# A change to a kernel

A Trainium2 kernel in raw Bass. Each change is traced through the code before it is run; then its result is given, and at the end why.

## The inputs

From the reference program:

~~~python
D_MODEL = 1024
BATCH = 1
SEQ = 256
DEPTH = 2
FOX_HEADS = 4
FOX_HEAD_DIM = 64
MOBA_HEADS = 4
MOBA_HEAD_DIM = 64
MOBA_BLOCK = 256
MOBA_TOPK = 3
MOBA_Q_CHUNK = 32
MLA_HEADS = 8
MLA_NOPE_DIM = 64
MLA_ROPE_DIM = 32
MLA_V_DIM = 64
MLA_Q_RANK = 256
MLA_KV_RANK = 128
ROPE_THETA = 10000.0
T5_BUCKETS = 32
T5_MAX_DISTANCE = 128
Q_BLOCK = 128
D_FF = -(-8 * D_MODEL // (3 * 256)) * 256
RMS_EPS = 1e-6
FOX_W = FOX_HEADS * FOX_HEAD_DIM
MOBA_W = MOBA_HEADS * MOBA_HEAD_DIM
MLA_W = MLA_HEADS * MLA_V_DIM
MIX_WIDTH = FOX_W + MOBA_W + MLA_W
IN_SIZES = (FOX_W, FOX_W, FOX_W, FOX_HEADS, MOBA_W, MOBA_W, MOBA_W, MLA_Q_RANK, MLA_KV_RANK, MLA_ROPE_DIM)
IN_WIDTH = 3 * FOX_W + FOX_HEADS + 3 * MOBA_W + MLA_Q_RANK + MLA_KV_RANK + MLA_ROPE_DIM
DEPTH_2 = 4
CHUNK = 64
N_MIXERS = 3
NORM_EPS = 1e-6
N_SUBLAYER_NORMS = 6
HG_EXPAND = 128
HG_HEADS = D_MODEL // HG_EXPAND
HG_F_DIM = HG_HEADS * HG_EXPAND
HG_V_DIM = D_MODEL // HG_HEADS
HG_BLOCK = 16
HG_MID = HG_BLOCK // 2
def setup_inputs(seed=0):
    out = dict(first_inputs(seed))
    for name, value in second_inputs(seed + 1).items():
        if name != "x":
            out[name + "_2"] = value
    return out
def setup_inputs(seed=0):
    import zlib
    import numpy as np
    out = dict(_drawn_inputs(seed))
    spreads = {}
    factors = {}
    for name, (base, spread) in spreads.items():
        noise = np.random.default_rng([zlib.crc32(name.encode()), seed]).standard_normal(out[name].shape)
        drawn = base * np.exp(spread * noise) if base else spread * noise
        out[name] = __import__('jax').numpy.asarray(drawn.astype(out[name].dtype))
    for name, factor in factors.items():
        out[name] = (out[name] * factor).astype(out[name].dtype)
    return out
~~~

## The kernel

This version passes the check below. Parts that the changes do not touch are left out, as marked.

~~~python
from contextlib import ExitStack, contextmanager
import numpy as np
import concourse.bass as bass
from concourse import mybir
F32 = mybir.dt.float32
F32R = mybir.dt.float32r
U32 = mybir.dt.uint32
ALU = mybir.AluOpType
ACT = mybir.ActivationFunctionType
AXX = mybir.AxisListType.X
P = 128
S = 256
NT = S // P
D = 1024
KD = D // P
# ... lines 16 to 19 left out
UNIT = 2080
RING = 3
EPS = 1e-6
NEG = -1e30
BIG = 3e38
HD = 64
IN_W = 1956
FOX_Q, FOX_K, FOX_V, MOBA_Q, MOBA_K, MOBA_V, C_Q, C_KV = 0, 256, 512, 772, 1028, 1284, 1540, 1796
ROPE = 32
# ... lines 29 to 32 left out
ADA_W = 2 * D
T5_W = 384
# ... lines 35 to 55 left out
def constants():
# ... lines 57 to 65 left out
    half = ROPE // 2
# ... lines 67 to 73 left out
    bucket = np.where(n < 16, n, np.minimum(large, 31))
# ... lines 75 to 88 left out
class Steps:
# ... lines 90 to 94 left out
    def step(self, name, sem=None, by=1):
        sem = sem or self.own
        key = sem.name
        self.count[key] = self.count.get(key, 0) + by
        if name:
            self.table[name] = (sem, self.count[key], tuple(i for i, _, _ in self.loops))
        return by
    def alias(self, other, name):
        self.table[other] = self.table[name]
    def sem_of(self, name):
        return self.table[name][0] if name in self.table else self.own
    def at(self, name, back=0):
        if name not in self.table:
            return 1
        sem, value, where = self.table[name]
        mine = {i: reg for i, reg, _ in self.loops}
        for i in where:
            if i not in mine:
                value += (self.trips[i] - 1) * self.per.get((i, sem.name), 0)
        if back:
            value -= back * self.per.get((self.loops[-1][0], sem.name), 0)
        for i in where:
            if i in mine:
                value = mine[i] * self.per.get((i, sem.name), 0) + value
        return value
    def units(self, value, which, ring=None):
        for i, reg, units in self.loops:
            value = reg * (16 * units[which] // ring if ring else units[which]) + value
        return value
# ... lines 124 to 129 left out
        before, r, n = dict(self.count), self.r, self.n
# ... lines 131 to 140 left out
def program(nc, A, out, table, per, trips):
    ctx = ExitStack()
    with ctx:
        def sb(name, shape, dt=F32):
            return ctx.enter_context(nc.sbuf_tensor(name, shape, dt))
        x = sb("x", [P, NT, D])
        xn = sb("xn", [P, NT, D])
        tmp = sb("tmp", [P, D])
        junk = sb("junk", [P, D], mybir.dt.bfloat16)
        raw = [sb(f"raw{i}", [P, UNIT]) for i in range(RING)]
# ... lines 151 to 154 left out
        a_hi = sb("a_hi", [P, 3, S], F32R)
        a_lo = sb("a_lo", [P, 3, S], F32R)
        ident = sb("ident", [P, P])
        ones = sb("ones", [P, P])
        stat = sb("stat", [P, 4, 8])
# ... lines 160 to 166 stand in the diff
            n = int(np.prod(shape))
            v = M[:, at[0]:at[0] + n]
            at[0] += n
            assert at[0] <= M.shape[1], at[0]
            names = "abcd"[:len(shape)]
            if len(shape) == 1:
                return v
            return v.rearrange(f"p ({' '.join(names)}) -> p {' '.join(names)}", **dict(zip(names[1:], shape[1:])))
# ... lines 175 to 181 stand in the diff
        B = [b[:, :] for b in B]
        def sem(name):
            return ctx.enter_context(nc.semaphore(name))
        tensor_step, scalar_step = sem("tensor_step"), sem("scalar_step")
        vector_step, gpsimd_step = sem("vector_step"), sem("gpsimd_step")
        unit_loaded = [sem(f"unit_loaded{i}") for i in range(RING)]
        job_loaded = [sem(f"job_loaded{i}") for i in range(RING)]
        job_summed = sem("job_summed")
# ... lines 190 to 196 stand in the diff
        nobody_waits = sem("nobody_waits")
        def steps(eng, own, start=()):
            return Steps(eng, own, nobody_waits, table, per, trips, start)
        skew = nc.dram_tensor("skew", (4, P * (T5_W + 1)), F32, kind="Internal").ap()
# ... lines 201 to 203 left out
        acc = m([ADA_W])
        tri = m([NT, S])
        causal = m([S])
        cs = m([2, NT, ROPE // 2])
        bforget = m([4])
        t5_bias = m([4, S])
        qf, kf, qm, km = m([4, S]), m([4, S]), m([2, S]), m([4, S])
        vfm = m([NT, 512])
        lat = m([NT, 420])
# ... lines 213 to 226 stand in the diff
        osb = xn
        at[0] = 0
# ... lines 229 to 245 left out
        at[0] = 0
# ... lines 247 to 256 left out
        lamrow = m([4, HD])
        lam2 = m([16])
        diff_row = m([S])
        do = xn
        at[0] = 0
        counts = m([4, S])
# ... lines 263 to 269 stand in the diff
            return w[r0:r0 + k * P, :].rearrange("(k p) n -> p k n", p=P)
        hgrn_units = [(g * D + c * CH) for c in range(4) for g in ((1, 0, 2, 3) if c else (2, 3, 1, 0))]
        def gains(p):
            if p[0] in "MF":
                a, b = {"M": (C_MIXA, C_MIXB), "F": (C_FFNA, C_FFNB)}[p[0]]
# ... lines 275 to 308 left out
        def _(sp):
# ... lines 310 to 319 left out
            def ada_unit(l, third, k):
                load(A["w_ada"][l][k * P:k * P + P, third * ADA_W:third * ADA_W + ADA_W], 1)
                st.n -= 1
# ... lines 323 to 326 left out
            def ffn(p, wgu, wdn):
                def jobs(place):
                    for n, (what, i) in enumerate(jobs_of(p).get(place, ()), job_number(p, place, 0) or 0):
# ... lines 330 to 334 left out
                        if what == "gate":
                            c = 2 * ADA_W + D
                            src = A["w_ada"][int(p[1])][2 * i * P:2 * i * P + 2 * P, c:c + D].rearrange("(k p) n -> p k n", p=P)
                            sp.dma_start(shape3(job_raw[slot], 2), src).then_inc(job_loaded[slot], 16)
                        else:
                            src = A["w_ada"][1][i * P:i * P + P, what * ADA_W:what * ADA_W + ADA_W]
# ... lines 341 to 367 left out
                    down(NCH - 2)
                down(NCH - 1)
# ... lines 370 to 377 stand in the diff
                           "q_f": cols(w_in, FOX_Q, CH), "k_f": cols(w_in, FOX_K, CH), "q_m": cols(w_in, MOBA_Q, CH),
                           "k_m": cols(w_in, MOBA_K, CH), "v_m": cols(w_in, MOBA_V, CH), "uq": wrows(A["w_uq"][l], 0, 2)}
                for e in MIX_LOADS[l]:
                    if e[0] == "m":
                        ada_unit(l, 1, int(e[1:]))
# ... lines 383 to 386 left out
                        load(w_ukv[:, c * 512:c * 512 + 512], 1)
                    elif e[:3] == "out":
# ... lines 389 to 394 stand in the diff
                if i % 3 == 0:
                    for c in hgrn_units:
                        load(cols(A["hgrn_w_in_2"][i // 3], c, CH))
                    out_rows(A["hgrn_w_out_2"][i // 3])
# ... lines 399 to 413 left out
        def _(pe):
# ... lines 415 to 518 left out
            def whole_input(p):
                for t in range(NT):
                    transposes(p, xn, t)
# ... lines 522 to 616 left out
            def mixer1(l):
# ... lines 618 to 622 left out
                def at(e):
                    st.r = first + MIX_LOADS[l].index(e)
# ... lines 625 to 630 left out
                for t in range(NT):
                    pe.wait_ge(vector_step, st.at(f"{p}.latn{t}"))
                    for k in range(3):
                        mm = pe.transpose(B[4 + (k // 2)][:, (k % 2) * S + t * P:(k % 2) * S + t * P + P],
                                          lat[:, t, k * P:k * P + P], ident[:, :])
                mm.then_inc(tensor_step, st.step(f"{p}.latT"))
                stationary_half(B[0], q_f, 1, f"{p}.q_f")
                pe.wait_ge(scalar_step, st.at(f"{p}.v_f.ev"))
                pe.wait_ge(vector_step, st.at(f"{p}.latT.h"))
                at("uq")
# ... lines 641 to 646 stand in the diff
                pe.wait_ge(scalar_step, st.at(f"{p}.q_f.ev"))
                at("ukv0")
                moving([[(B[0], 512)], [(B[4], 512)]], f"{p}.ukv0", 512, a_hi[:, 2:3, :], a_lo[:, 2:3, :], 1, 512)
# ... lines 650 to 778 left out
                pe.wait_ge(unit_split, st.at(f"{p}.acc2"))
# ... lines 780 to 787 left out
                pe.wait_ge(vector_step, st.at(f"{p}.ada2"))
            def sum_rows(name, src, banks):
# ... lines 790 to 798 stand in the diff
                    if c:
                        pe.wait_ge(st.sem_of(f"{p}.{e}{c - 1}.ev"), st.at(f"{p}.{e}{c - 1}.ev"))
# ... lines 801 to 805 left out
                def scores(c):
# ... lines 807 to 814 left out
                    for h in range(2):
                        for t in range(NT):
                            ts = slice(t * P, t * P + P)
# ... lines 818 to 827 left out
                    for i in range(4):
                        h, t = divmod(i, NT)
                        half = slice(i * P // 2, i * P // 2 + P // 2)
# ... lines 831 to 895 left out
            def diff(p):
                units = {}
                def half(e, c):
# ... lines 899 to 988 left out
            def pooling(p):
# ... lines 990 to 993 left out
                for g in POOL_ORDER:
# ... lines 995 to 1000 left out
                    if g != POOL_ORDER[-1]:
                        mm.then_inc(tensor_step, st.step(f"{p}o.tr{g}"))
                g = POOL_ORDER[-1]
                mm.then_inc(unit_multiplied, st.step(f"{p}o.tr{g}", unit_multiplied))
                for n in (0, 2):
                    pair = POOL_ORDER[n:n + 2]
                    into_y_pair(p, [f"{p}.out{v}" for v in pair],
# ... lines 1008 to 1014 stand in the diff
                mm.then_inc(tensor_step, st.step("t5.rows"))
            def columns(name, n, b, src):
# ... lines 1017 to 1042 stand in the diff
                    pe.wait_ge(vector_step, st.at("F0.post"))
                    pe.wait_ge(job_summed, st.at("M1.acc0"))
                    sum_columns("M1.cols0", acc_next, B[3])
# ... lines 1046 to 1051 left out
            pe.wait_ge(vector_step, st.at("M1.ada0"))
            mixer1(1)
            ffn("F1", gate_of_last)
            pe.wait_ge(vector_step, st.at("F1.post"))
# ... lines 1056 to 1060 left out
        def _(act):
# ... lines 1062 to 1068 left out
            def copy(out, in_, scale=1.0):
                return act.activation(out, in_, ACT.Copy, scale=scale)
# ... lines 1071 to 1103 left out
            def by_token(out, bank):
                for t in range(NT):
                    mm = act.activation(out[:, t, :], bank[:, t * CH:t * CH + CH], ACT.Identity, scale=stat[:, 2, t:t + 1])
                return mm
            def move_inverse(p, out, bank):
                act.wait_ge(tensor_step, st.at(f"{p}.inverse"))
                copy(out, bank[:, 0:S]).then_inc(scalar_step, st.step(f"{p}.inverse.ev"))
            def to_h(p, t, a=None, b=None):
# ... lines 1112 to 1117 stand in the diff
                                           scale=a(k), bias=b(k) if b else 0.0)
                    i.then_inc(scalar_step, st.step(f"{p}.hh{t}.{g}"))
            def ffn(p, lead, after=lambda c: None):
                def move_low(p, tag, which, banks):
                    for c in range(2):
                        mm = copy(low_part[:, c * S:c * S + S], B[banks[c]][:, S:2 * S])
                    mm.then_inc(scalar_step, st.step(f"{p}.{tag}.{which}_low"))
# ... lines 1125 to 1184 left out
            def mixer1(l):
# ... lines 1186 to 1213 left out
                for k in range(3):
                    i = act.activation(a_hi[:, k, :], B[4 + k // 2][:, (k % 2) * S:(k % 2) * S + S], ACT.Copy,
                                       scale=col[:, C_QLAT + k:C_QLAT + k + 1])
# ... lines 1217 to 1375 left out
            def diff(p):
# ... lines 1377 to 1386 left out
                def exponentials(j):
# ... lines 1388 to 1391 left out
                    for i in (2 * j, 2 * j + 1):
                        mm = act.activation(dp[:, i % 4, 0:w], dss[:, i % 4, 0:w], ACT.Exp, scale=-1.0,
                                            bias=dstat[:, 0, i:i + 1], accum_out=dstat[:, 1, i:i + 1])
# ... lines 1395 to 1401 left out
                def to_out(u):
# ... lines 1403 to 1405 left out
                    act.activation(o_hi[u], shape3(B[(7, 7, 0, 1)[u]], 2), ACT.Identity,
                                   scale=col[:, C_SUBS:C_SUBS + 1]).then_inc(scalar_step, st.step(f"{p}.ohh{u}"))
# ... lines 1408 to 1435 left out
            def pooling(p):
# ... lines 1437 to 1439 left out
                for u in POOL_ORDER:
                    hi(KD * CH)
                    act.wait_ge(unit_multiplied, st.at(f"{p}.p{u}"))
                    copy(pu[:, 2 * u:2 * u + 2, :], shape3(B[u], 2)).then_inc(scalar_step, st.step(f"{p}.p{u}.ev"))
# ... lines 1444 to 1447 left out
                for g in POOL_ORDER:
                    act.wait_ge(st.sem_of(f"{p}o.tr{g}"), st.at(f"{p}o.tr{g}"))
                    for k in (2 * g, 2 * g + 1):
                        i = act.activation(h_hi[:, k, :], B[g][:, (k % 2) * S:(k % 2) * S + S], ACT.Identity,
                                           scale=col[:, C_PSCALE + k:C_PSCALE + k + 1])
# ... lines 1453 to 1504 stand in the diff
            boundary("M0", "F0", "M0.x", LEAD)
            ffn("F0", LEAD, between_chunks)
            act.wait_ge(vector_step, st.at("M1.ada0"))
            boundary("F0", "M1", "F0.x", LEAD)
# ... lines 1509 to 1522 left out
        def _(dve):
# ... lines 1524 to 1533 left out
            def ts(o, i, a, b, op0=ALU.mult, op1=ALU.add):
                return dve.tensor_scalar(o, i, a, b, op0, op1) if b is not None else \
                    dve.tensor_scalar(o, i, a, None, op0)
            def tt(o, a, b, op):
                return dve.tensor_tensor(o, a, b, op)
            def spread(row, parts, k=2):
                return row[parts, :].unsqueeze(1).to_broadcast([parts.stop - parts.start, k, S])
            def pre(p, t):
                dve.wait_ge(gpsimd_step, st.at(f"{p}.rs{t}"))
                for g in range(2):
                    ts(xn[:, t, g * 512:g * 512 + 512], x[:, t, g * 512:g * 512 + 512], stat[:, 2, t:t + 1], None)\
                        .then_inc(vector_step, st.step(f"{p}.xn{t}.{g}"))
# ... lines 1546 to 1572 left out
            def to_h(p, t, a=None, b=None):
                a, b = gains(p) if a is None else (a, b)
                for g in range(2):
                    dve.wait_ge(scalar_step, st.at(f"{p}.hh{t}.{g}"))
                    part = lambda k: B[4 + 2 * t + k // 4][:, (k % 4) * P:(k % 4) * P + P]
                    if b:
                        for k in range(4 * g, 4 * g + 4):
                            ts(tmp[:, k * P:k * P + P], part(k), a(k), b(k))
                        dve.drain()
                    for k in range(4 * g, 4 * g + 4):
                        o, h = h_lo[:, k, t * P:t * P + P], h_hi[:, k, t * P:t * P + P].bitcast(F32)
                        if b:
                            i = dve.tensor_tensor(o, tmp[:, k * P:k * P + P], h, ALU.subtract)
                        else:
                            i = dve.scalar_tensor_tensor(o, part(k), a(k), h, ALU.mult, ALU.subtract)
                    i.then_inc(vector_step, st.step(f"{p}.h{t}.{g}"))
# ... lines 1589 to 1679 left out
            def mac(p, third, k, o):
                if k == 0:
                    dve.wait_ge(bias_loaded, st.at(f"{p}.bias{third}"))
                dve.wait_ge(unit_loaded[st.r % RING], st.units(16 * (st.r // RING + 1), 0, RING))
                dve.wait_ge(unit_split, st.units(st.r + RING, 0))
                dve.scalar_tensor_tensor(o, raw[st.r % RING][:, 0:ADA_W], col[:, C_C + k:C_C + k + 1], o,
                                                 ALU.mult, ALU.add).then_inc(unit_split, st.step(f"{p}.acc{third}", unit_split))
                st.r += 1
            def mac_half(p, i, o, bias):
                if bias and i == 0:
                    dve.wait_ge(bias_loaded, st.at(bias))
                dve.wait_ge(unit_loaded[st.r % RING], st.units(16 * (st.r // RING + 1), 0, RING))
                dve.wait_ge(unit_split, st.units(st.r + RING, 0))
                slot = raw[st.r % RING]
                dve.scalar_tensor_tensor(o, slot[:, 0:D], col[:, C_C + 2 * i:C_C + 2 * i + 1], o, ALU.mult, ALU.add)\
                    .then_inc(vector_step, st.step(f"{p}.even{i}"))
                dve.wait_ge(vector_step, st.at(f"{p}.even{i}"))
# ... lines 1697 to 1702 stand in the diff
                ts(col[:, C_MIXB:C_MIXB + KD], B[3][:, 0:KD], 1.0, None)
                dve.scalar_tensor_tensor(col[:, C_MIXA:C_MIXA + KD], B[3][:, KD:2 * KD], 1.0, col[:, C_MIX:C_MIX + KD],
                                         ALU.add, ALU.mult).then_inc(vector_step, st.step(f"M{l}.ada0"))
            def gate_gain(p, g, rows, gains):
                dve.wait_ge(tensor_step, st.at(rows))
                dve.wait_ge(st.sem_of(gains), st.at(gains))
                for c in range(2):
                    tt(g[:, c * 512:c * 512 + 512], g[:, c * 512:c * 512 + 512], B[(6, 7)[c] if p[0] == "M" else (2, 3)[c]], ALU.mult)\
                        .then_inc(vector_step, st.step(f"{p}.post"))
            def mixer1(l):
                p = f"M{l}"
                first = st.r - 2
                def at(e):
                    st.r = first + MIX_LOADS[l].index(e)
# ... lines 1717 to 1748 left out
                ts(qlat[:, 1, :, :].rearrange("p h d -> p (h d)")[:, 0:512], B[3], 1.0, None).then_inc(vector_step, st.step(f"{p}.uq.ev1"))
                lo_of("k_f")
                for c in range(2):
                    dve.wait_ge(unit_multiplied, st.at(f"{p}.ukv{c}"))
                    for t in range(NT):
                        v = B[[(0, 4), (5, 1)][c][t]].rearrange("p (h d) -> p h d", h=4)
                        ts(klat[:, t, 4 * c:4 * c + 4, 0:HD], v[:, :, 0:HD], 1.0, None)
                        ts(vc[:, t, c * CH:c * CH + CH].rearrange("p (h d) -> p h d", h=4), v[:, :, HD:P], 1.0, None).then_inc(vector_step, st.step(f"{p}.ukv{c}.ev"))
                lo_of("q_m")
# ... lines 1758 to 1763 stand in the diff
                    if j >= 3:
                        dve.wait_ge(tensor_step, st.at(f"{p}.t{j - 3}"))
                    for t in range(NT):
                        w, s = (t + 1) * P, 2 * j + t
                        bias = t5_bias[:, h, S - w:S] if kind == "moba" else causal[:, S - w:S]
# ... lines 1769 to 1773 left out
                def move_keys(g):
                    dve.wait_ge(tensor_step, st.at(f"{p}.ctk{g}"))
                    ts(kcT[0:MLA_QK, 2 * g:2 * g + 2, :], shape3(B[7][0:MLA_QK, :], 2), 1.0, None).then_inc(vector_step, st.step(f"{p}.ck{g}"))
# ... lines 1777 to 1857 left out
            def hgrn(p):
# ... lines 1859 to 1914 left out
                def masked(c):
# ... lines 1916 to 1923 left out
                    for n, (w, far) in enumerate(zip((16, 32, 64), regions)):
# ... lines 1925 to 1927 left out
                        shape = lambda v: v.rearrange("p (b j) -> p b j", j=w)
# ... lines 1929 to 2140 left out
            def lower_bounds():
# ... lines 2142 to 2148 left out
                dve.drain()
                for i in range(4):
                    tt(lb(i), lb(i), mx, ALU.mult)
                dve.drain()
                tt(sm, lb(0), lb(1), ALU.add)
                dve.drain()
                tt(sm, sm, lb(2), ALU.add)
                dve.drain()
                tt(sm, sm, lb(3), ALU.add)
                dve.drain()
                v = lambda i: col[:, C_LBV + 8 * i:C_LBV + 8 * i + 8]
                tt(v(0), lb(0), lb(0), ALU.subtract)
# ... lines 2161 to 2194 stand in the diff
            def gate_of_last(c):
                if c == 7:
                    gate_gain("F1", post[1], "F1.rows2", "F1.gain")
            mixer1(0)
            boundary("M0", "F0", 0, 1.0, LEAD)
# ... lines 2200 to 2213 left out
        def _(pool):
# ... lines 2215 to 2248 left out
            def acc_bias(third, l, o):
                pool.memset(o, 0.0).then_inc(gpsimd_step, st.step(f"M{l}.zero{third}"))
                pool.wait_ge(gpsimd_step, st.at(f"M{l}.zero{third}"))
                pool.dma_start(o[0:1, :], A["b_ada"][l:l + 1, third * ADA_W:third * ADA_W + ADA_W])\
                    .then_inc(bias_loaded, st.step(f"M{l}.bias{third}", bias_loaded, 16))
            def vec(t, l):
                return t[l:l + 1, :].rearrange("a (k p) -> (a k) p", p=P)
            def group_norm(p, kind):
# ... lines 2257 to 2264 left out
                pool.tensor_tensor(stat[:, 2, both], stat[:, 1, both], half_power[:, 0:2], ALU.pow)\
                    .then_inc(gpsimd_step, st.step(f"{p}.ors.{kind}"))
# ... lines 2267 to 2273 stand in the diff
                    st.apart()
                    pool.tensor_scalar(stat[:, 1, i0:4:2], stat[:, 0, i0:4:2], 1.0 / w, EPS, ALU.mult, ALU.add).then_inc(gpsimd_step, st.step(f"{p}.lms{n}"))
                pool.wait_ge(gpsimd_step, st.at(f"{p}.lmsk"))
                st.apart()
                pool.tensor_tensor(stat[:, 2, 0:4], stat[:, 1, 0:4], half_power[:, 0:4], ALU.pow).then_inc(gpsimd_step, st.step(f"{p}.rsl"))
                pool.wait_ge(scalar_step, st.at(f"{p}.gates.ev"))
                st.apart()
                pool.wait_ge(vectors_loaded, st.at(f"L{l}.loaded"))
                st.apart()
                pool.tensor_tensor(ft[:, 0], lat[:, :, 416:420], bforget.unsqueeze(1).to_broadcast([P, NT, 4]),
                                           ALU.add).then_inc(gpsimd_step, st.step(f"{p}.z"))
                pool.wait_ge(scalar_step, st.at(f"{p}.expz"))
                st.apart()
                pool.tensor_scalar(ft[:, 1], ft[:, 1], 1.0, None, ALU.add).then_inc(gpsimd_step, st.step(f"{p}.onez"))
# ... lines 2288 to 2291 left out
                st.apart()
                for h in range(2):
# ... lines 2294 to 2299 stand in the diff
                half = ROPE // 2
                for tag, v, heads in (("q", qlat, MLA_H), ("k", None, 1)):
                    if v is None:
                        x1 = lat[:, :, 384:384 + half]
                        x2 = lat[:, :, 384 + half:384 + ROPE]
# ... lines 2305 to 2364 left out
            def constants_for(i):
# ... lines 2366 to 2376 left out
                elif i == 1:
                    pool.dma_start(cdist, A["K_chunk_dist"])\
                        .then_inc(vectors_loaded, st.step(f"{p}.c0", vectors_loaded, 16))
                    pool.dma_start(lamrow.rearrange("p a b -> p (a b)"), A["diff_lambda_2"].rearrange("a b c -> a (b c)").to_broadcast([P, 4 * HD]))\
                        .then_inc(vectors_loaded, st.step(f"{p}.const", vectors_loaded, 16))
                    pool.memset(dk, 0.0).then_inc(gpsimd_step, st.step(f"{p}.zero"))
                else:
                    pool.dma_start(counts.rearrange("p a b -> p (a b)"), A["K_counts"])\
                        .then_inc(vectors_loaded, st.step(f"{p}.const", vectors_loaded, 16))
            def layer_vectors(l, name):
                for v, r, k in (("g_mix_pre", 0, 8), ("g_ffn_pre", 8, 8), ("g_group", 16, 8), ("g_q_lat", 24, 2),
                                ("g_kv_lat", 26, 1)):
                    pool.dma_start(rows[r:r + k, :], vec(A[v], l))\
# ... lines 2390 to 2419 stand in the diff
            pool.wait_ge(vector_step, st.at("F0.x1"))
            gain_row("F1", 1, 1)
            mixer1(1)
            boundary("M1", "F1")
            def post_gain(s):
# ... lines 2425 to 2427 left out
                pool.dma_start(post[s % 2][:, :], A["norm_gains_2"][i, 2 * j + 1:2 * j + 2, :].to_broadcast([P, D]))\
                    .then_inc(post_gain_loaded[s % 2], st.step(f"{names[s]}.post", post_gain_loaded[s % 2], 16))
# ... lines 2430 to 2444 left out
def kernel(**inputs):
# ... lines 2446 to 2449 left out
    def build(table, per, trips):
        nc = _bacc.Bacc("TRN2", target_bir_lowering=False, num_devices=1)
        A = {k[3:]: nc.dram_tensor(k, a.shape, mybir.dt.from_np(a.dtype), kind="ExternalInput").ap()
# ... lines 2453 to 2461 left out
~~~

## The check

Each version is built for the chip and then run in the instruction-level simulator with its race detector on. The run must end, and the outputs must be finite and agree with the reference within bounds. A version can fail by a data race, a semaphore race, a deadlock, NaN or inf, wrong values, a read of memory that it has not written, or a refusal by the build. The simulator fills memory that was never written with NaN and refuses most reads of bytes that still belong to an earlier tile. The race detector takes semaphore waits and drains, with what follows from them, as order. Queue order serves between TensorE's matmuls and transposes, except in the row-tile case below; on another engine it does not order a compute instruction's write after an earlier compute instruction's read, whatever the distance. It also counts as data races, when nothing orders them, two engines on one PSUM bank and 32-partition quadrant, reads included; two matmuls from different row tiles of one tiling mode into one bank and quadrant; and two Pool instructions in which different Q7 cores both read or both write the same 16 partitions, the cores being counted from each operand's start partition. A wait on an engine's compute instruction covers its earlier compute instructions. Most reads of SBUF or PSUM bytes last written under another tensor's name are refused, padding included.

## Change 1, to the kernel above

~~~diff
--- before.py
+++ after.py
@@ -160,7 +160,7 @@
         half_power = sb("half_power", [P, 8])
         post = [sb(f"post{i}", [P, D]) for i in range(2)]
         rows = sb("rows", [P, P])
-        col = sb("col", [P, 246])
+        col = sb("col", [P, 278])
         M = sb("M", [P, 19932])
         at = [0]
         def m(shape):
@@ -175,7 +175,7 @@
         C_MIX, C_FFN, C_GROUP, C_QLAT, C_KVLAT, C_C = 0, 8, 16, 24, 26, 27
         C_MIXA, C_MIXB, C_FFNA, C_FFNB = 40, 48, 56, 64
         C_SUB = 72
-        C_LB, C_GN, C_SUBLN, C_PSCALE, C_LBV, C_OML, C_SUBS = 168, 200, 202, 203, 212, 228, 244
+        C_LB, C_GN, C_SUBLN, C_PSCALE, C_LBV, C_OML, C_SUBS, C_BIAS, C_PART = 168, 200, 202, 203, 212, 228, 244, 246, 262
         B = [ctx.enter_context(nc.psum_tensor(f"B{i}", [P, 512], F32)) for i in range(4)]
         Yt = ctx.enter_context(nc.psum_tensor("Y", [P, NT, D], F32))
         B += [Yt[:, i // 2, (i % 2) * 512:(i % 2) * 512 + 512] for i in range(4)]
@@ -190,7 +190,9 @@
         unit_rounded = sem("unit_rounded")
         unit_split = sem("unit_split")
         unit_multiplied = sem("unit_multiplied")
-        c_loaded, inputs_loaded, gains_loaded = sem("c_loaded"), sem("inputs_loaded"), sem("gains_loaded")
+        c_loaded, t5_loaded, x_loaded, gains_loaded = sem("c_loaded"), sem("t5_loaded"), sem("x_loaded"), sem("gains_loaded")
+        early_loaded = [sem(f"early_loaded{i}") for i in range(5)]
+        early_summed, tables_loaded = sem("early_summed"), sem("tables_loaded")
         vectors_loaded, bias_loaded = sem("vectors_loaded"), sem("bias_loaded")
         post_gain_loaded = [sem(f"post_gain_loaded{i}") for i in range(2)]
         t5_moved, t5_returned, output_stored = sem("t5_moved"), sem("t5_returned"), sem("output_stored")
@@ -213,14 +215,14 @@
         logf = m([NT, P]); ft = m([2, NT, 4])
         acc_next = M[:, at[0]:at[0] + ADA_W]
         job_raw = []
+        early_raw = [M[:, at[0] + i * ADA_W:at[0] + i * ADA_W + ADA_W] for i in range(5)]
         qlat = m([NT, MLA_H, MLA_QK]); klat = m([NT, MLA_H, MLA_QK]); vc = m([NT, 512])
         rot = [xn[:, i // 2, 512 + (i % 2) * 256:768 + (i % 2) * 256] for i in range(4)]
         krot = m([NT, ROPE])
         job_raw += [M[:, at[0] + i * ADA_W:at[0] + i * ADA_W + ADA_W] for i in range(2)]
         qcT, kcT = m([MLA_H, S]), m([MLA_H, S])
-        bucket = kcT[:, 0:2, :].rearrange("p a b -> p (a b)")[:, 0:T5_W]
         t5_lhs = vfm[:, 0, :]
-        t5_rows = klat.rearrange("p a b c -> p (a b c)").rearrange("p (h j) -> p h j", h=4)
+        t5_rows = [post[i][:, 0:2 * T5_W].rearrange("p (h j) -> p h j", h=2) for i in range(2)]
         job_raw += [M[:, at[0]:at[0] + ADA_W]]
         ssb, pT = m([3, P + S]), m([2, P + S])
         stats = m([4, 32])
@@ -263,7 +265,12 @@
         pu = m([KD, S])
         ps_a = [m([2, S]) for _ in range(2)]
         ppT = m([KD, S])
-        rows_c, rows_v, rows_w = (tmp[:, i * P:i * P + P] for i in range(3))
+        rows_c, ident_c = tmp[:, 0:P], tmp[:, P:P + 8]
+        bucket = tmp[:, 3 * P:3 * P + T5_W]
+        rows_v, rows_w = (xn[:, 1, i * P:i * P + P] for i in range(2))
+        EARLY_DIRECT, EARLY_SUMMED = 3, (4, 5, 6, 7)
+        def half_columns(v, g):
+            return v.rearrange("p (a b) -> p a b", a=2)[:, :, g * (v.shape[1] // 4):(g + 1) * (v.shape[1] // 4)]
         def cols(w, c0, n):
             return w[:, c0:c0 + n].rearrange("(k p) n -> p k n", p=P)
         def wrows(w, r0, k):
@@ -370,8 +377,17 @@
             def out_rows(w, order=range(4)):
                 for u in order:
                     load(wrows(w, u * 2 * P, 2), 2)
-            for k in range(KD):
-                ada_unit(0, 0, k)
+            def early_unit(k):
+                i = k - EARLY_DIRECT
+                sp.dma_start(early_raw[i], A["w_ada"][0][k * P:k * P + P, 0:ADA_W]).then_inc(early_loaded[i], 16)
+            ada_unit(0, 0, 0)
+            early_unit(EARLY_DIRECT)
+            ada_unit(0, 0, 1)
+            ada_unit(0, 0, 2)
+            for t in range(NT):
+                sp.dma_start(x[:, t, :], A["x"][0, t * P:t * P + P, :]).then_inc(x_loaded, st.step("x.loaded", x_loaded, 16))
+            for k in EARLY_SUMMED:
+                early_unit(k)
             for l in range(LAYERS):
                 w_in, w_ukv, w_out = A["w_in"][l], A["w_ukv"][l], A["w_out"][l]
                 sources = {"c_q": cols(w_in, C_Q, CH), "c_kv": cols(w_in, IN_W - CH, CH), "v_f": cols(w_in, FOX_V, CH + 4),
@@ -389,6 +405,10 @@
                         load(wrows(w_out, int(e[3:]) * 2 * P, 2), 2)
                     else:
                         load(sources[e], 2 if e == "uq" else KD)
+                    if l == 0 and e == "v_f":
+                        for dst, src in ((tri.rearrange("p a b -> p (a b)"), A["K_tri"]), (cs[:, 0].rearrange("p a b -> p (a b)"), A["K_cos"]),
+                                         (cs[:, 1].rearrange("p a b -> p (a b)"), A["K_sin"]), (causal, A["K_causal"])):
+                            sp.dma_start(dst, src).then_inc(tables_loaded, st.step("tables", tables_loaded, 16))
                 ffn(f"F{l}", A["w_gate_up"][l], A["w_down"][l])
             for i in range(4):
                 ffn(f"{i}a", A["ffn1_w_in_2"][i], A["ffn1_w_out_2"][i])
@@ -641,6 +661,7 @@
                 moving([[(B[1], 512), (B[2][:, 0:256], 256)], [(B[3], 512), (B[2][:, 256:512], 256)]],
                        f"{p}.uq", 768, a_hi, a_lo, 2, 768)
                 pe.wait_ge(gpsimd_step, st.at(f"{p}.logf"))
+                pe.wait_ge(tables_loaded, st.at("tables"))
                 for t in range(NT):
                     mm = pe.matmul(B[6][:, 0:S], logf[:, t, :], tri[:, t, :], start=t == 0, stop=t == NT - 1)
                 mm.then_inc(tensor_step, st.step(f"{p}.F"))
@@ -790,9 +811,9 @@
                 for c, b in enumerate(banks):
                     mm = pe.matmul(B[b], ones[:, :], src[:, c * 512:c * 512 + 512], start=True, stop=True)
                 mm.then_inc(tensor_step, st.step(name))
-            def sum_columns(name, src, o):
-                for k in range(src.shape[1] // P):
-                    mm = pe.matmul(o[:, k:k + 1], src[:, k * P:k * P + P], ones[:, 0:1], start=True, stop=True)
+            def sum_columns(name, src, o, by=ones[:, 0:1], which=None):
+                for k in range(src.shape[1] // P) if which is None else which:
+                    mm = pe.matmul(o[:, k:k + 1], src[:, k * P:k * P + P], by, start=True, stop=True)
                 mm.then_inc(tensor_step, st.step(name))
             def hgrn(p):
                 def stationary_unit(u, e, c):
@@ -1008,7 +1029,8 @@
                                 [(h_hi[:, 2 * v:2 * v + 2, :], h_lo[:, 2 * v:2 * v + 2, :]) for v in pair], n == 0, n == 2,
                                 lambda t, i: None if t else pe.wait_ge(vector_step, st.at(f"{p}o.h{pair[i]}")))
             def bias_rows():
-                pe.wait_ge(vector_step, st.at("t5.lhs"))
+                pe.wait_ge(gpsimd_step, st.at("t5.lhs"))
+                pe.wait_ge(t5_loaded, st.at("t5.loaded"))
                 for h in range(4):
                     mm = pe.matmul(B[h][:, 0:T5_W], t5_lhs[0:33, h * P:h * P + P], bucket[0:33, :],
                                    start=True, stop=True)
@@ -1017,26 +1039,37 @@
                 pe.wait_ge(st.sem_of(f"{name}.loaded"), st.at(f"{name}.loaded"))
                 st.apart()
                 pe.transpose(B[b][:, 0:n], src[0:n, :], ident[0:n, 0:n]).then_inc(tensor_step, st.step(f"{name}.T"))
-            columns("c", 8, 4, rows_c)
-            pe.wait_ge(inputs_loaded, st.at("const.loaded"))
+            pe.wait_ge(c_loaded, st.at("c.loaded"))
+            pe.transpose(B[4][:, 0:8], rows_c[0:8, :], ident_c[0:8, 0:8]).then_inc(tensor_step, st.step("c.T"))
+            pe.wait_ge(scalar_step, st.at("c.col"))
+            pe.wait_ge(early_loaded[0], 16)
+            sum_columns("M0.direct", early_raw[0], B[3], col[:, C_C + EARLY_DIRECT:C_C + EARLY_DIRECT + 1])
+            pe.wait_ge(t5_loaded, st.at("t5.loaded"))
+            columns("L0", 43, 2, rows)
+            pe.wait_ge(vector_step, st.at("M0.part.1"))
             bias_rows()
-            pe.wait_ge(scalar_step, st.at("c.col"))
-            whole_input("M0")
+            for t in range(NT):
+                pe.wait_ge(scalar_step, st.at(f"M0.xn{t}"))
+                for k in range(KD):
+                    mm = pe.transpose(B[4 + 2 * t + k // 4][:, (k % 4) * P:(k % 4) * P + P], xn[:, t, k * P:k * P + P], ident[:, :])
+                    if k % 4 == 3:
+                        mm.then_inc(tensor_step, st.step(f"M0.tr{t}.{k // 4}"))
             pe.wait_ge(scalar_step, st.at("t5.ev"))
-            columns("L0", 27, 2, rows)
-            columns("V", 96, 0, rows_v)
-            columns("W", 43, 1, rows_w)
             pe.wait_ge(gpsimd_step, st.at("zeros"))
-            st.r += KD
-            pe.wait_ge(unit_split, st.at("M0.acc0"))
-            sum_columns("M0.cols0", acc, B[3])
-            pe.wait_ge(vector_step, st.at("M0.ada0"))
-            pe.wait_ge(scalar_step, st.at("W.col"))
+            st.r += RING
+            for g in range(2):
+                pe.wait_ge(early_summed, len(EARLY_SUMMED) + g)
+                sum_columns(f"M0.cols0.{g}", acc, B[2 - g], which=[k + 4 * g for k in (0, 1, 2, 3, 8, 9, 10, 11)])
+            pe.wait_ge(vector_step, st.at("M0.ada0.1"))
             def between_chunks(c):
                 if c == 1:
                     columns("L1", 27, 2, rows)
+                elif c == 2:
+                    columns("V", 96, 3, rows_v)
+                    pe.wait_ge(scalar_step, st.at("L1.col"))
+                    columns("W", 43, 2, rows_w)
                 elif c == 4:
-                    pe.wait_ge(scalar_step, st.at("L1.col"))
+                    pe.wait_ge(scalar_step, st.at("W.col"))
                     pe.wait_ge(job_summed, st.at("F0.acc2"))
                     sum_rows("F0.rows2", acc[:, D:2 * D], (2, 3))
                 elif c == 8:
@@ -1112,6 +1145,8 @@
                 a, b = gains(p) if a is None else (a, b)
                 for g in range(2):
                     act.wait_ge(tensor_step, st.at(f"{p}.tr{t}.{g}"))
+                    if p == "M0":
+                        act.wait_ge(vector_step, st.at(f"M0.ada0.{g}"))
                     for k in range(4 * g, 4 * g + 4):
                         i = act.activation(h_hi[:, k, t * P:t * P + P],
                                            B[4 + 2 * t + k // 4][:, (k % 4) * P:(k % 4) * P + P], ACT.Identity,
@@ -1453,52 +1488,43 @@
                     i.then_inc(scalar_step, st.step(f"{p}o.hh{g}"))
                 hi(2 * D)
                 rest_out()
-            for dst, src in ((rows_c[0:8, :], A["c"].rearrange("a (k p) -> (a k) p", p=P)), (ident[:, :], A["K_ident"])):
+            for dst, src in ((rows_c[0:8, :], A["c"].rearrange("a (k p) -> (a k) p", p=P)), (ident_c[0:8, :], A["K_ident"][0:8, 0:8])):
                 act.dma_start(dst, src).then_inc(c_loaded, st.step("c.loaded", c_loaded, 16))
-            for dst, src in ((lat[0:32, 0, 0:4], A["t5_table"]), (bucket, A["K_bucket"]), (x[:, 0, :], A["x"][0, 0:P, :]), (x[:, 1, :], A["x"][0, P:S, :])):
-                act.dma_start(dst, src).then_inc(inputs_loaded, st.step("const.loaded", inputs_loaded, 16))
+            for dst, src in ((lat[0:32, 0, 0:4], A["t5_table"]), (ident[:, :], A["K_ident"]), (bucket[0:33, :], A["K_bucket"][0:33, :])):
+                act.dma_start(dst, src).then_inc(t5_loaded, st.step("t5.loaded", t5_loaded, 16))
             act.wait_ge(tensor_step, st.at("c.T"))
             act.activation(col[:, C_C:C_C + KD], B[4][:, 0:KD], ACT.Silu).then_inc(scalar_step, st.step("c.col"))
-            for dst, src in ((causal, A["K_causal"]), (tri.rearrange("p a b -> p (a b)"), A["K_tri"]),
-                             (cs[:, 0].rearrange("p a b -> p (a b)"), A["K_cos"]),
-                             (cs[:, 1].rearrange("p a b -> p (a b)"), A["K_sin"])):
-                act.dma_start(dst, src).then_inc(gains_loaded, st.step("W.loaded", gains_loaded, 16))
-            for i in range(4):
-                for j in range(3):
-                    act.dma_start(rows_v[(3 * i + j) * 8:(3 * i + j) * 8 + 8, :],
-                                  A["norm_gains_2"][i, 2 * j:2 * j + 1, :].rearrange("a (k p) -> (a k) p", p=P))\
-                        .then_inc(gains_loaded, st.step("W.loaded", gains_loaded, 16))
-            for v, r, k in (("hgrn_lb_raw_2", 0, 32), ("hgrn_gnorm_2", 32, 2), ("diff_subln_2", 34, 1),
-                            ("pool_scale_2", 35, 8)):
-                act.dma_start(rows_w[r:r + k, :], A[v].rearrange("a (k p) -> (a k) p", p=P))\
-                    .then_inc(gains_loaded, st.step("W.loaded", gains_loaded, 16))
-            st.alias("V.loaded", "W.loaded")
-            act.wait_ge(inputs_loaded, st.at("const.loaded"))
+            act.wait_ge(tensor_step, st.at("L0.T"))
+            copy(col[:, 0:27], B[2][:, 0:27])
+            copy(col[:, C_BIAS:C_BIAS + 2 * KD], B[2][:, 27:43]).then_inc(scalar_step, st.step("L0.col"))
+            act.wait_ge(x_loaded, st.at("x.loaded"))
             for t in range(NT):
                 square(f"M0.sq{t}", t, x[:, t, :])
+            for t in range(NT):
+                act.wait_ge(gpsimd_step, st.at(f"M0.rs{t}"))
+                act.activation(xn[:, t, :], x[:, t, :], ACT.Identity, scale=stat[:, 2, t:t + 1]).then_inc(scalar_step, st.step(f"M0.xn{t}"))
             act.wait_ge(tensor_step, st.at("t5.rows"))
             for h in range(4):
-                copy(t5_rows[:, h, :], B[h][:, 0:T5_W]).then_inc(scalar_step, st.step("t5.ev"))
+                copy(t5_rows[h // 2][:, h % 2, :], B[h][:, 0:T5_W]).then_inc(scalar_step, st.step("t5.ev"))
             act.wait_ge(scalar_step, st.at("t5.ev"))
-            act.dma_start(skew.rearrange("h (p j) -> p h j", j=T5_W + 1)[:, :, 0:T5_W], t5_rows)\
-                .then_inc(t5_moved, st.step("t5.out", t5_moved, 16))
-            act.wait_ge(tensor_step, st.at("L0.T"))
-            copy(col[:, 0:27], B[2][:, 0:27]).then_inc(scalar_step, st.step("L0.col"))
-            act.wait_ge(tensor_step, st.at("V.T"))
-            copy(col[:, C_SUB:C_SUB + 96], B[0][:, 0:96]).then_inc(scalar_step, st.step("V.col"))
-            act.wait_ge(tensor_step, st.at("W.T"))
-            copy(col[:, C_LB:C_LB + 43], B[1][:, 0:43]).then_inc(scalar_step, st.step("W.col"))
-            st.r += KD
+            for i in range(2):
+                act.dma_start(skew[2 * i:2 * i + 2].rearrange("h (p j) -> p h j", j=T5_W + 1)[:, :, 0:T5_W], t5_rows[i])\
+                    .then_inc(t5_moved, st.step("t5.out", t5_moved, 16))
+            st.r += RING
             hi(LEAD)
+            to_h("M0", 0)
             hi(LEAD)
-            act.wait_ge(vector_step, st.at("M0.ada0"))
-            for t in range(NT):
-                to_h("M0", t)
+            to_h("M0", 1)
             def between_chunks(c):
                 if c == 1:
                     act.wait_ge(tensor_step, st.at("L1.T"))
                     copy(col[:, 0:27], B[2][:, 0:27]).then_inc(scalar_step, st.step("L1.col"))
-                elif c == 3:
+                elif c == 2:
+                    act.wait_ge(tensor_step, st.at("V.T"))
+                    copy(col[:, C_SUB:C_SUB + 96], B[3][:, 0:96]).then_inc(scalar_step, st.step("V.col"))
+                    act.wait_ge(tensor_step, st.at("W.T"))
+                    copy(col[:, C_LB:C_LB + 43], B[2][:, 0:43]).then_inc(scalar_step, st.step("W.col"))
+                elif c == 4:
                     act.wait_ge(vector_step, st.at("lb.in"))
                     act.activation(col[:, C_LB:C_LB + 32], col[:, C_LB:C_LB + 32], ACT.Exp).then_inc(scalar_step, st.step("lb.exp"))
             mixer1(0)
@@ -1697,6 +1723,41 @@
                 dve.scalar_tensor_tensor(o, slot[:, D:2 * D], col[:, C_C + 2 * i + 1:C_C + 2 * i + 2], o, ALU.mult, ALU.add)\
                     .then_inc(unit_split, st.step(f"{p}.acc2", unit_split))
                 st.r += 1
+            def first_mac(k):
+                dve.wait_ge(unit_loaded[st.r % RING], st.units(16 * (st.r // RING + 1), 0, RING))
+                dve.wait_ge(unit_split, st.units(st.r + RING, 0))
+                v, c = raw[st.r % RING][:, 0:ADA_W], col[:, C_C + k:C_C + k + 1]
+                i = dve.scalar_tensor_tensor(acc, v, c, acc, ALU.mult, ALU.add) if k else ts(acc, v, c, None)
+                i.then_inc(unit_split, st.step("M0.ring", unit_split))
+                st.r += 1
+            def early_mac(i):
+                k = EARLY_SUMMED[i]
+                dve.wait_ge(early_loaded[k - EARLY_DIRECT], 16)
+                if i:
+                    dve.wait_ge(early_summed, i)
+                else:
+                    dve.wait_ge(unit_split, st.at("M0.ring"))
+                v, c = early_raw[k - EARLY_DIRECT], col[:, C_C + k:C_C + k + 1]
+                if i < len(EARLY_SUMMED) - 1:
+                    dve.scalar_tensor_tensor(acc, v, c, acc, ALU.mult, ALU.add).then_inc(early_summed, 1)
+                else:
+                    for g in range(2):
+                        o = half_columns(acc, g)
+                        dve.scalar_tensor_tensor(o, half_columns(v, g), c, o, ALU.mult, ALU.add).then_inc(early_summed, 1)
+            def direct_part():
+                dve.wait_ge(scalar_step, st.at("L0.col"))
+                dve.wait_ge(tensor_step, st.at("M0.direct"))
+                tt(col[:, C_PART:C_PART + KD], B[3][:, 0:KD], col[:, C_BIAS:C_BIAS + KD], ALU.add).then_inc(vector_step, st.step("M0.part.0"))
+                dve.scalar_tensor_tensor(col[:, C_PART + KD:C_PART + 2 * KD], B[3][:, KD:2 * KD], 1.0,
+                                         col[:, C_BIAS + KD:C_BIAS + 2 * KD], ALU.add, ALU.add).then_inc(vector_step, st.step("M0.part.1"))
+            def first_half_modulation(g):
+                dve.wait_ge(vector_step, st.at("M0.part.1"))
+                dve.wait_ge(tensor_step, st.at(f"M0.cols0.{g}"))
+                s = lambda c: slice(c + 4 * g, c + 4 * g + 4)
+                tt(col[:, s(C_PART + KD)], B[2 - g][:, s(KD)], col[:, s(C_PART + KD)], ALU.add)
+                tt(col[:, s(C_MIXB)], B[2 - g][:, s(0)], col[:, s(C_PART)], ALU.add)
+                dve.drain()
+                tt(col[:, s(C_MIXA)], col[:, s(C_PART + KD)], col[:, s(C_MIX)], ALU.mult).then_inc(vector_step, st.step(f"M0.ada0.{g}"))
             def first_modulation(l):
                 dve.wait_ge(scalar_step, st.at(f"L{l}.col"))
                 dve.wait_ge(tensor_step, st.at(f"M{l}.cols0"))
@@ -1758,6 +1819,7 @@
                 dve.wait_ge(unit_multiplied, st.at(f"{p}.k_f"))
                 heads(kf, B[3], f"{p}.k_f.ev")
                 dve.wait_ge(t5_returned, st.at("t5.bias"))
+                dve.wait_ge(tables_loaded, st.at("tables"))
                 def maxima(j):
                     kind, h = HEADS[j]
                     dve.wait_ge(tensor_step, st.at(f"{p}.s{j}"))
@@ -2161,34 +2223,23 @@
                 tt(v(1), sm, lb(0), ALU.subtract)
                 dve.drain()
                 ts(col[:, C_OML:C_OML + 16], col[:, C_LBV:C_LBV + 16], -1.0, 1.0)
-            dve.wait_ge(gpsimd_step, st.at("zeros"))
-            for v, even, odd in ((qf, 96, 32), (kf, HD, 0)):
-                dve.memset(v[even:even + 1, 0:4:2, :], 1.0)
-                dve.memset(v[odd:odd + 1, 1:4:2, :], 1.0).then_inc(vector_step, st.step("ones"))
             dve.wait_ge(scalar_step, st.at("c.col"))
-            for k in range(2):
-                mac("M0", 0, k, acc)
-            dve.wait_ge(inputs_loaded, st.at("const.loaded"))
-            for h in range(4):
-                ts(t5_lhs[0:32, h * P:h * P + P], lat[0:32, 0, h:h + 1].to_broadcast([32, P]), 1.0, None)
-            dve.memset(t5_lhs[32:33, :], NEG).then_inc(vector_step, st.step("t5.lhs"))
-            for k in range(2, 4):
-                mac("M0", 0, k, acc)
-            for t in range(NT):
-                pre("M0", t)
-            for k in range(4, KD):
-                mac("M0", 0, k, acc)
+            for k in range(RING):
+                first_mac(k)
+            direct_part()
+            for i in range(len(EARLY_SUMMED)):
+                early_mac(i)
+            first_half_modulation(0)
+            first_half_modulation(1)
             lo(LEAD)
+            to_h("M0", 0)
             lo(LEAD)
-            first_modulation(0)
-            for t in range(NT):
-                to_h("M0", t)
+            to_h("M0", 1)
             def between_chunks(c):
-                if c == 2:
+                if c == 3:
                     lower_bounds_in()
-                elif c == 4:
+                elif c == 5:
                     lower_bounds()
-                elif c == 5:
                     gate_gain("F0", post[1], "F0.rows2", "F0.gain")
                 elif c == 9:
                     first_modulation(1)
@@ -2267,7 +2318,7 @@
             def mixer1(l):
                 p = f"M{l}"
                 if l == 0:
-                    pool.wait_ge(tensor_step, st.at("M0.cols0"))
+                    pool.wait_ge(tensor_step, st.at("M0.cols0.1"))
                     acc_bias(1, 0, acc)
                 for n, i0, w in (("q", 0, CH), ("k", 1, P)):
                     pool.wait_ge(scalar_step, st.at(f"{p}.sqk1"))
@@ -2294,6 +2345,7 @@
                     c = SUM_ROWS[h]
                     pool.tensor_tensor(logf[:, :, c:c + 33:32], ft[:, 0, :, h:4:2], ft[:, 1, :, h:4:2], ALU.subtract)\
                         .then_inc(gpsimd_step, st.step(f"{p}.logf"))
+                pool.wait_ge(tables_loaded, st.at("tables"))
                 for e in ("uq.ev", "uq.ev1", "ukv1.ev"):
                     pool.wait_ge(st.sem_of(f"{p}.{e}"), st.at(f"{p}.{e}"))
                     st.apart()
@@ -2390,30 +2442,56 @@
                         .then_inc(vectors_loaded, st.step(f"{name}.{v}", vectors_loaded, 16))
                 pool.dma_start(bforget, A["b_forget"][l:l + 1, :].to_broadcast([P, 4]))\
                     .then_inc(vectors_loaded, st.step(f"{name}.loaded", vectors_loaded, 16))
-            acc_bias(0, 0, acc)
-            pool.memset(half_power[:, :], -0.5).then_inc(gpsimd_step, st.step("half"))
-            pool.memset(ones[:, :], 1.0)
-            pool.memset(logf, 0.0)
-            pool.memset(qf, 0.0)
-            pool.memset(kf, 0.0)
-            pool.memset(km, 0.0).then_inc(gpsimd_step, st.step("zeros"))
+            pool.memset(half_power[:, :], -0.5)
+            pool.memset(ones[:, :], 1.0).then_inc(gpsimd_step, st.step("half"))
+            pool.dma_start(rows[27:43, :], A["b_ada"][0:1, 0:ADA_W].rearrange("a (k p) -> (a k) p", p=P))\
+                .then_inc(vectors_loaded, st.step("L0.bias", vectors_loaded, 16))
             layer_vectors(0, "L0")
+            pool.wait_ge(gpsimd_step, st.at("half"))
+            pool.memset(t5_lhs[32:33, :], NEG).then_inc(gpsimd_step, st.step("t5.masked"))
+            pool.wait_ge(t5_loaded, st.at("t5.loaded"))
+            pool.wait_ge(gpsimd_step, st.at("t5.masked"))
+            for h in range(4):
+                d = pool.tensor_copy(t5_lhs[0:32, h * P:h * P + P], lat[0:32, 0, h:h + 1].to_broadcast([32, P]))
+            d.then_inc(gpsimd_step, st.step("t5.lhs"))
+            pool.wait_ge(gpsimd_step, st.at("t5.lhs"))
             def gain_row(name, g, l):
                 v = A["g_mix_post" if name[0] == "M" else "g_ffn_post"]
                 pool.dma_start(post[g][:, :], v[l:l + 1, :].to_broadcast([P, D]))\
                     .then_inc(post_gain_loaded[g], st.step(f"{name}.gain", post_gain_loaded[g], 16))
-            gain_row("M0", 0, 0)
-            gain_row("F0", 1, 0)
             boundary(None, "M0")
+            pool.memset(logf, 0.0)
+            pool.memset(qf, 0.0)
+            pool.memset(kf, 0.0)
+            pool.memset(km, 0.0).then_inc(gpsimd_step, st.step("zeros.all"))
+            pool.wait_ge(gpsimd_step, st.at("zeros.all"))
+            for v, even, odd in ((qf, 96, 32), (kf, HD, 0)):
+                pool.memset(v[even:even + 1, 0:4:2, :], 1.0)
+                d = pool.memset(v[odd:odd + 1, 1:4:2, :], 1.0)
+            d.then_inc(gpsimd_step, st.step("zeros"))
+            pool.wait_ge(gpsimd_step, st.at("zeros"))
             pool.wait_ge(t5_moved, st.at("t5.out"))
             pool.dma_start(t5_bias, skew[:, 0:P * T5_W].rearrange("h (p j) -> p h j", j=T5_W)[:, :, P - 1:P - 1 + S])\
                 .then_inc(t5_returned, st.step("t5.bias", t5_returned, 16))
+            gain_row("M0", 0, 0)
+            gain_row("F0", 1, 0)
             mixer1(0)
             boundary("M0", "F0")
             pool.wait_ge(vector_step, st.at("M0.x1"))
             gain_row("M1", 0, 1)
             acc_bias(0, 1, acc_next)
             layer_vectors(1, "L1")
+            pool.wait_ge(tensor_step, st.at("F0.tr1.1"))
+            for i in range(4):
+                for j in range(3):
+                    pool.dma_start(rows_v[(3 * i + j) * 8:(3 * i + j) * 8 + 8, :],
+                                   A["norm_gains_2"][i, 2 * j:2 * j + 1, :].rearrange("a (k p) -> (a k) p", p=P))\
+                        .then_inc(gains_loaded, st.step("W.loaded", gains_loaded, 16))
+            for v, r, k in (("hgrn_lb_raw_2", 0, 32), ("hgrn_gnorm_2", 32, 2), ("diff_subln_2", 34, 1),
+                            ("pool_scale_2", 35, 8)):
+                pool.dma_start(rows_w[r:r + k, :], A[v].rearrange("a (k p) -> (a k) p", p=P))\
+                    .then_inc(gains_loaded, st.step("W.loaded", gains_loaded, 16))
+            st.alias("V.loaded", "W.loaded")
             pool.wait_ge(tensor_step, st.at("F0.rows2"))
             acc_bias(1, 1, acc)
             boundary("F0", "M1")
~~~

### Trace

1. Hunks in order.
- `col` grows to 278 columns; `C_BIAS`=246, `C_PART`=262.
- New semaphores: `t5_loaded`, `x_loaded`, `early_loaded[0..4]`, `early_summed`, `tables_loaded`.
- `early_raw[0..4]` alias `M` from `qlat` on; `t5_rows` move into `post[0..1]`.
- `ident_c` and `bucket` move into `tmp`; `rows_v`, `rows_w` into `xn[:, 1]`.
- SP: ring units k=0..2, early units k=3..7, `x`, the tables.
- PE: `tables` wait; `sum_columns` gains `by`, `which`; new opening on B0..B7; V and W columns at chunk 2.
- ACT: `to_h` waits on `M0.ada0.g`; new opening, `xn`, `t5.ev`, two skew DMAs.
- DVE: `first_mac`, `early_mac`, `direct_part`, `first_half_modulation`; memsets, `t5_lhs` and `pre("M0")` removed.
- Pool: `t5_lhs`, memsets, bias rows 27..42, gain rows later, V/W loads.

2. Shapes. `C_PART + 2*KD` = 278 fits `col`; the growth is 128 bytes a partition. `bucket` is `tmp[:, 384:768]`, clear of `ident_c` at 128..136. `t5_rows` take 768 of 1024 columns. `early_raw` spans 5×2048 = 10240 columns from column 11444 of `M` (2048+512+256+64+4+1024+3584+1024+840+256+16 = 9628 by the printed `m` calls, so 11444 is wrong; the start is 9628). The end is 19868, inside 19932. All of it lies under the name `M`.

3. B3. PE writes `M0.direct` into columns 0..15 after `c.col` and `early_loaded[0]`; both operands are in SBUF. `direct_part` waits for `M0.direct` and `L0.col`, and each instruction has one PSUM input. `bias_rows` overwrites B3 after `pe.wait_ge(vector_step, st.at("M0.part.1"))`. That also covers B2: DVE waited for `L0.col`, ACT's last read of B2, before `part.1`.

4. Can that wait cycle? `part.1` needs three `first_mac` calls (ring units, `c.col`) and `L0.col`. `L0.col` needs `L0.T`, which needs Pool's `L0.loaded`, issued with no wait in front. `vectors_loaded` then counts the bias DMA, five vectors and `bforget`, 112 in all, and `L0.loaded` is that total. ACT's `xn` needs `x_loaded` = 32 and Pool's `M0.rs`; Pool reaches `boundary(None, "M0")` after `t5_loaded` = 48 only. No cycle forms.

5. `acc` chain. k=0 writes with `ts`, so the removed `acc_bias(0, 0, acc)` is not needed; the bias enters through `C_BIAS`. k=1,2 wait on `unit_split` at r+3, as `mac` does; the initial count is set in lines left out. `early_mac(0)` waits for `M0.ring`; i=1,2,3 wait for `early_summed` 1,2,3; i=3 increments twice, to 4 and 5. PE waits for 4+g. Half g=0 covers columns 0..511 and 1024..1535, blocks 0..3 and 8..11; g=1 covers 4..7 and 12..15, matching `k + 4*g`. SP, PE, ACT and DVE advance `st.r` by 3, equal to the three `ada_unit` calls.

6. B2 and B1 for `cols0`. PE waits for `t5.ev` first. g=0 writes B2, g=1 writes B1, so DVE's read of B2 and PE's write of B1 are in different banks. `mixer1(0)` on PE starts after `M0.ada0.1`, which covers both reads and every read of `early_raw`.

7. `first_half_modulation`. The two adds write `C_PART+KD` (in place) and `C_MIXB`; a drain precedes the read for `C_MIXA`. g=1 touches disjoint columns. The value is (1 + scale)·gain and shift, with k=3 and bias from `C_PART`. It is right.

8. B4..B7. The `c` transpose is read by `c.col`, which PE waits for before the `xn` transposes. ACT `to_h` writes four blocks, increments `hh{t}.{g}`; DVE then reads bank `4+2t+g` while ACT is on a later bank. DVE's own `to_h` follows `ada0.1` with `lo(LEAD)` between; its waits on `hh0.0` and `hh0.1` carry ACT's waits on `ada0.0` and `ada0.1`, so the pointer scalars are ordered. DVE's `to_h("M0")` writes `tmp[:, k*P:...]`, over `rows_c`, `ident_c` and `bucket`. Their PE readers (`c.T`, `t5.rows`) precede `cols0.0`, which DVE waited for. That closes it.

9. `stat[:, 2]`. ACT now reads it for `xn` after `M0.rs{t}`. The next Pool write, `rsl`, comes after `M0.cols0.1`, and PE waited for `M0.xn1` before that. Closed by that chain.

10. `post`. ACT writes `t5_rows`, waits for `t5.ev`, issues two DMAs; `t5.out` = 32. Pool waits for it before `gain_row("M0")` and `gain_row("F0")` overwrite `post`. The skew read follows the same wait.

11. `t5_lhs` on Pool. The memset at partition 32 is waited for (`t5.masked`) before the copies. Four `tensor_copy` instructions follow with no wait; each starts at partition 0 over 32 partitions, so cores 0 and 1 take the same partitions each time, and the columns are disjoint. A self-wait on `t5.lhs` follows. The first memsets are closed by the wait on `half`; the DMAs between them are issued from the queue.

12. The ones memsets, moved from DVE to Pool. After `zeros.all` the loop issues four with no wait: `qf[96:97]`, `qf[32:33]`, `kf[64:65]`, `kf[0:1]`. Counting from each start partition, core 0 writes in all four. The check flags different cores writing the same 16 partitions. Among the four, the groups 96..111, 32..47, 64..79 and 0..15 are distinct. Against the full memsets, where cores 6, 2, 4 wrote those groups, the wait on `zeros.all` gives order. The later Pool writes follow the wait on `zeros`. The earlier neighbour is `boundary(None, "M0")`, on full partitions, with its lines left out.

13. Removed waits. DVE's wait on `zeros` is gone; PE waits for `zeros` before `cols0`, which DVE waits for, and ACT follows through `ada0`. The old step `ones` was DVE's own. `lat[0:32, 0, 0:4]` is read by Pool before `t5.lhs`, which PE waits for before any `lat` writer. `t5_lhs` in `vfm` is read by `t5.rows`, ahead of mixer writes.

14. Tables. `tri`, `causal`, `cs` lie before `early_raw` and nothing earlier touches them. All four DMAs give 64; PE, DVE and Pool each wait for 64. Later SP job loads into `job_raw` are gated in lines left out.

15. V and W in `xn[:, 1, 0:256]`. Pool loads them after `F0.tr1.1`, PE's last read of `xn` for F0; the DVE write of `F0.xn1` precedes that transpose. `W.loaded` = 16×16 = 256. `layer_vectors(1)` rewrites `rows[0:27]` long after `L0.T`. At c=2 PE writes B3 with V and, after `L1.col`, B2 with W. Is B3 free at chunk 2? The passing code writes B2 at c=1 and B2, B3 at c=4, so the printed uses agree; the `ffn` bank choice is left out. The previous B3 readers belong to `mixer1(0)`. At c=4 the wait on `W.col` covers `V.col`. ACT reads B3 while PE writes B2, different banks.

16. Lower bounds. `lower_bounds_in` moves to c=3, after `W.col` at ACT's c=2; its wait is left out. `lb.exp` at c=4 precedes `lower_bounds` at c=5. DVE at c=3 needs PE's c=2 transposes, which need Pool's loads and, for W, ACT's `L1.col` from c=1, and Pool needs `M0.x1` and `F0.tr1.1`, both before the chunks. The order between ACT's and PE's hooks for equal c matches the passing c=1 pair. The next write to V's and W's bytes of `xn`, for M1, follows `F0.post`, after the V and W transposes.

17. Weighing. No printed line gives a certain fault. The riskiest new accesses are the partition-offset Pool memsets, closed by the waits on `zeros.all` and `zeros`, and DVE's `tmp` write over `bucket`, closed by the wait on `M0.cols0.0`. The remaining risk is a race in left-out lines around B3 at chunk 2. The version should pass.

Verdict before the run: it passes the check (chance of passing: 66 in 100).

### Result

The version passed the check. It also gave the right result on a Trainium2 chip.

## Why change 1 passed

A near version failed with a data race:

~~~text
PsumBankConflict: PSUM bank conflict (core 0): DVE READ(B2) and the earlier PE WRITE(B2) both use PSUM bank 2, partitions 0-31, and nothing orders them: the earlier instruction is PE instruction #54 and engine DVE is only synchronized with PE instructions through #46.
Prior Instruction I-1052 :  PE Matmult out=[dt.float32@B2_set+15:[[512, 128], [1, 1]]] in=[dt.float32@ones_set:[[128, 128], [1, 1]], dt.float32@M_set+1920:[[19932, 128], [1, 128]]] start_tensor_calc=True stop_tensor_calc=True tile_size=(128, 128) tile_position=(0, 0)  update:S[tensor_step]++1
[cut]
~~~

From that version to this one:

~~~diff
--- before.py
+++ after.py
@@ -1060,5 +1060,5 @@
             for g in range(2):
                 pe.wait_ge(early_summed, len(EARLY_SUMMED) + g)
-                sum_columns(f"M0.cols0.{g}", acc, B[2], which=[k + 4 * g for k in (0, 1, 2, 3, 8, 9, 10, 11)])
+                sum_columns(f"M0.cols0.{g}", acc, B[2 - g], which=[k + 4 * g for k in (0, 1, 2, 3, 8, 9, 10, 11)])
             pe.wait_ge(vector_step, st.at("M0.ada0.1"))
             def between_chunks(c):
@@ -1755,6 +1755,6 @@
                 dve.wait_ge(tensor_step, st.at(f"M0.cols0.{g}"))
                 s = lambda c: slice(c + 4 * g, c + 4 * g + 4)
-                tt(col[:, s(C_PART + KD)], B[2][:, s(KD)], col[:, s(C_PART + KD)], ALU.add)
-                tt(col[:, s(C_MIXB)], B[2][:, s(0)], col[:, s(C_PART)], ALU.add)
+                tt(col[:, s(C_PART + KD)], B[2 - g][:, s(KD)], col[:, s(C_PART + KD)], ALU.add)
+                tt(col[:, s(C_MIXB)], B[2 - g][:, s(0)], col[:, s(C_PART)], ALU.add)
                 dve.drain()
                 tt(col[:, s(C_MIXA)], col[:, s(C_PART + KD)], col[:, s(C_MIX)], ALU.mult).then_inc(vector_step, st.step(f"M0.ada0.{g}"))
~~~

The tightest place is the two-half `sum_columns` into PSUM at the opening. PE writes `M0.cols0.0`, then waits only for `early_summed` to reach 5 and writes `M0.cols0.1`. Of the two halves, DVE's `first_half_modulation(0)` waits only for `M0.cols0.0`, so its reads can overlap PE's second half.

`B[2 - g]` keeps this right: half 0 lives in B2 and half 1 in B1, so DVE reads B2 while PE writes B1. B1 is free by then, because `pe.wait_ge(scalar_step, st.at("t5.ev"))` covers ACT's read of it.

In the near version both halves used `B[2]`, with disjoint columns. The message names a PE matmul into `B2_set+15` from `M_set+1920`: k=15, 15×128 = 1920, the last matmul of g=1. DVE is synchronized through #46 and the write is #54, eight matmuls later, so the read is g=0's: g=1's read waits for `M0.cols0.1`, which this matmul signals.

The rule is stated by the check and by the Trainium skill, "PSUM — Partial Sum Buffer": two engines on one bank and quadrant collide even at different columns, raising an error and mostly giving readers wrong data. The near version on a chip: not run.

The trace in hindsight. Step 6 decided it: g=0 in B2, g=1 in B1.

The one false number is step 2's start column 11444 for `early_raw`, which the step itself corrected to 9628 (recounted from the printed `m` calls: start 9628, end 19868).

Step 5's initial `unit_split` count, step 12's `boundary` neighbour, step 14's job loads, step 15's B3 at chunk 2 and step 16's `lower_bounds_in` wait rested on left-out lines. The pass settles these for the detector, including the partition-offset Pool memsets.

To carry over. When a TensorE result is split into halves so that another engine can start on the first half, check that the halves sit in different PSUM banks (or quadrants), or that the reader waits for the last write, or that TensorE waits for the reader of the first half before it writes the second; disjoint columns of one bank do not separate them.
